# A change to a kernel

A Trainium2 kernel in Tile. Each change is traced through the code before it is run; then its result is given, and at the end why.

## The inputs

From the reference program:

~~~python
D_MODEL = 2048
BATCH = 1
SEQ = 256
DEPTH = 1
GRID_W = 64
WIN_H = 8
WIN_W = 16
Q_BLOCK = 128
HEAD_DIM = 128
NA_WIDTH = D_MODEL // 2
NA_HEADS = NA_WIDTH // HEAD_DIM
SSM_WIDTH = D_MODEL // 4
SSM_CH = 16
SSM_GROUPS = SSM_WIDTH // SSM_CH
SSM_STATE = 64
MEM_WIDTH = D_MODEL // 4
MEM_HEADS = 4
MEM_HEAD_DIM = MEM_WIDTH // MEM_HEADS
N_MEM = 256
MIX_WIDTH = NA_WIDTH + SSM_WIDTH + MEM_WIDTH
IN_WIDTH = 3 * NA_WIDTH + SSM_WIDTH + MEM_WIDTH
D_FF = 4 * D_MODEL
EPS = 1e-6
DT_MIN = 1e-3
DT_MAX = 1e-1
LAM_RE_MAX = -1e-4
kernel_name = "hybrid_natten_s5_memory_block"
_first_inputs = setup_inputs
_narrow_inputs = setup_inputs
~~~

The reference program's inputs, by name, type and shape:

~~~text
x: float32 [1, 256, 2048]
mem: float32 [1, 256, 2048]
norm_mix_pre: float32 [1, 2048]
w_in: float32 [1, 2048, 4096]
na_rpb: float32 [1, 8, 15, 31]
ssm_lam_re: float32 [1, 2, 32, 64]
ssm_lam_im: float32 [1, 2, 32, 64]
ssm_log_dt: float32 [1, 2, 32]
ssm_b_re: float32 [1, 2, 32, 64, 16]
ssm_b_im: float32 [1, 2, 32, 64, 16]
ssm_c_re: float32 [1, 2, 32, 16, 64]
ssm_c_im: float32 [1, 2, 32, 16, 64]
ssm_d: float32 [1, 32, 16]
w_glu: float32 [1, 512, 512]
b_glu: float32 [1, 512]
mem_norm: float32 [1, 2048]
w_mem_kv: float32 [1, 2048, 1024]
out_norm_na: float32 [1, 1024]
out_norm_ssm: float32 [1, 512]
out_norm_mem: float32 [1, 512]
w_out: float32 [1, 2048, 2048]
norm_mix_post: float32 [1, 2048]
norm_mlp_pre: float32 [1, 2048]
w_ff1: float32 [1, 2048, 8192]
w_ff2: float32 [1, 8192, 2048]
norm_mlp_post: float32 [1, 2048]
~~~

## The kernel

This version passes the check below. Parts that the changes do not touch are left out, as marked.

~~~python
import math
from contextlib import ExitStack
import numpy as np
import concourse.bass as bass
import concourse.tile as tile
from concourse import mybir
from concourse._compat import with_exitstack
from concourse.masks import make_identity
F32 = mybir.dt.float32
F32R = mybir.dt.float32r
I32 = mybir.dt.int32
AF = mybir.ActivationFunctionType
ALU = mybir.AluOpType
AX = mybir.AxisListType
PSUM = bass.MemoryType.PSUM
S = 256
D = 2048
KT = D // 128
DFF = 4 * D
GRID_W = 64
WIN_H = 8
WIN_W = 16
NAH = 8
MEMH = 4
EPS = 1e-6
LAM_RE_MAX = -1e-4
WSTEP, WROW = 576, 1248
NB = S // 4
LEV = 6
SCALE = 128 ** -0.5
MASKED = -3.0e38
WIN_K = 160
CH = 8
G1 = 6
HALF = DFF // 2 // 128
LASTK = 12
MARGIN = 200.0
LAG = (1200.0, 2600.0, 1600.0)
SH_V = 1e9
SH_G = 500.0
BACK_V, BACK_G, BACK_A, BACK_TREE = 2600.0, 4000.0, 3000.0, 1700.0
WARM0, WARM1 = 7, 10
SUM_LAG = 5000.0
LAM_BACK = 900.0
GLU_AT = 2
V_PRE, V_MEM, V_NA, V_SSM, V_MO, V_POST, V_MLP, V_BGLU, V_D, NV = 0, 16, 32, 40, 44, 48, 64, 80, 84, 88
def plan():
    p = []
    def k_outer(m, cols, rows=KT):
        for k in range(rows):
            p.extend((m, k, c) for c in cols)
    def out_outer(m, cols, ks):
        for c in cols:
            p.extend((m, k, c) for k in ks)
    k_outer("w_in", list(range(24, 28)) + list(range(28, 32)))
    k_outer("w_mem_kv", range(8), KT - 2)
    for cols in (range(4), range(4, 8)):
        for k in range(KT - 2, KT):
            p.extend(("w_mem_kv", k, c) for c in cols)
    for g in range(2):
        k_outer("w_in", range(16 + 4 * g, 20 + 4 * g))
        for h in range(4 * g, 4 * g + 4):
            out_outer("w_in", (h, 8 + h), range(KT))
    for ks in (range(12, 16), range(8), range(8, 12)):
        for o in range(4):
            if o == GLU_AT and len(ks) == 8:
                out_outer("w_glu", range(4), range(4))
            for k in ks:
                p.extend(("w_out", k, c) for c in range(4 * o, 4 * o + 4))
    for h in range(2):
        b = HALF * h
        if h == 0:
            k_outer("w_ff1", range(b, b + G1))
            out_outer("w_ff1", range(b + G1, b + HALF), range(KT))
        else:
            out_outer("w_ff1", range(b, b + HALF), range(KT))
        for o in range(4):
            for k in range(b, b + HALF):
                p.extend(("w_ff2", k, c) for c in range(4 * o, 4 * o + 4))
    assert len(p) % CH == 0
    return p
def stream(mats):
    p = plan()
    out = np.empty((len(p) // CH, 128, CH, 128), np.float32)
    flat = {n: w.reshape(w.shape[0] // 128, 128, w.shape[1] // 128, 128) for n, w in mats.items()}
    for i, (m, k, c) in enumerate(p):
        out[i // CH, :, i % CH, :] = flat[m][k, :, c, :]
    return out.reshape(len(p) // CH, 128, CH * 128)
@with_exitstack
def hybrid_kernel(ctx: ExitStack, tc: tile.TileContext, A: dict, out: bass.AP, dbg=None):
    nc = tc.nc
    ctx.enter_context(tc.manual_schedule())
    mult, add, sub = ALU.mult, ALU.add, ALU.subtract
    clk = dict(V=0.0, G=0.0, A=0.0, E=0.0)
    chain = [None, 0.0]
    def book(e, cost):
        t = max(clk[e], clk["E"])
        if chain[0] is not None and chain[0] != e:
            t = max(t, chain[1])
        clk[e] = t + cost
        if chain[0] is not None:
            chain[:] = [e, t + cost + MARGIN]
    class Engine:
        def __init__(self, e, raw):
            self.e, self.raw = e, raw
        def __getattr__(self, name):
            f = getattr(self.raw, name)
            e = self.e
            def call(o, *a, **kw):
                n = 1
                for d in o.shape[1:]:
                    n *= d
                if e == "E":
                    m = a[0].shape[-1]
                    if name == "transpose":
                        c = 110.0 if n == 128 else 50.0
                    elif a[0].dtype == F32R:
                        c = n * 0.4225
                    else:
                        c = max(n, 128) * 1.69 * (0.31 if m == 32 else 1.0 if m > 64 else 0.27) if n > 4 else 110.0
                elif name == "tensor_reduce":
                    c = 80 + 1.04 * a[0].shape[1] * a[0].shape[2]
                elif e == "A":
                    c = (205 + 0.83 * n + (80 if isinstance(kw.get("scale"), bass.AP) or "bias" in kw else 0)
                         + (186 if "accum_out" in kw else 0))
                elif e == "V":
                    c = (72 if n > 64 else 140) + n * {"tensor_copy": 0.52, "reciprocal": 8.0, "tensor_tensor_scan": 1.04,
                                   "tensor_scalar": 0.76, "memset": 0.3}.get(name, 1.04)
                else:
                    c = 155 + n * {"tensor_scalar": 0.9, "memset": 0.0, "tensor_copy": 1.6}.get(name, 2.1)
                if e == "V" and n > 64 and name == "tensor_tensor" and any(
                        abs(x.ap[-1][0]) >= 4 for x in (o, a[0]) if x.ap[-1][1] > 1):
                    c += 0.9 * n
                book(e, c)
                return f(o, *a, **kw)
            return call
    V, G, ACT, PE = (Engine(e, r) for e, r in zip("VGAE", (nc.vector, nc.gpsimd, nc.scalar, nc.tensor)))
    const = ctx.enter_context(tc.tile_pool(name="const", bufs=1))
    wpool = ctx.enter_context(tc.tile_pool(name="wpool", bufs=3))
    small = ctx.enter_context(tc.tile_pool(name="small", bufs=4))
    ps = ctx.enter_context(tc.tile_pool(name="ps", bufs=1, space=PSUM))
    def acc():
        return ps.tile([128, 512], F32, name="acc", tag="bank", bufs=6)
    def att():
        return ps.tile([128, 512], F32, name="att", tag="bank", bufs=6)
    def big():
        return ps.tile([128, 1024], F32, name="big", tag="big", bufs=1)
    def tt(eng, o, a, b, op):
        eng.tensor_tensor(o, a, b, op=op)
    def stt(o, a, s, b, op0, op1):
        V.scalar_tensor_tensor(o, a, s, b, op0=op0, op1=op1)
    def ts(o, a, s1, op0, s2=None, op1=None, eng=None):
        if op1 is None:
            (eng or V).tensor_scalar(o, a, s1, None, op0=op0)
        else:
            (eng or V).tensor_scalar(o, a, s1, s2, op0=op0, op1=op1)
    def act(o, i, f=AF.Copy, **kw):
        ACT.activation(o, i, f, **kw)
    def split_task(h, l, src, g):
        act(h, src, AF.Copy, scale=g)
        yield
        stt(l, src, g, h.bitcast(F32), mult, sub)
    def split(h, l, src, g):
        act(h, src, AF.Copy, scale=g)
        stt(l, src, g, h.bitcast(F32), mult, sub)
    BD2 = const.tile([128, 2, 6, 128], F32, name="BD2")
    V.memset(BD2.rearrange("p a b c -> p (a b c)"), 0.0)
    BD = BD2[:, 0]
    vecs = const.tile([128, NV], F32, name="vecs")
    nc.scalar.dma_start(vecs, A["vecs"])
    dummy = small.tile([128, 2], F32, name="dummy", bufs=1)
    act(dummy, BD[:, 0, 0:2], AF.Exp)
    lam = const.tile([128, 3, 32], F32, name="lam")
    nc.scalar.dma_start(lam, A["lam"])
    def keep_warm(p, n):
        for _ in range(n):
            PE.matmul(p[:, 0:128], BD[:, 0, :], BD[:, 1, :], start=True, stop=True, skip_group_check=True)
    keep_warm(acc(), WARM0)
    ident = const.tile([128, 128], F32, name="ident")
    make_identity(nc, ident)
    ones = const.tile([128, 2], F32, name="ones")
    G.memset(ones, 1.0)
    mhalf = const.tile([128, 2], F32, name="mhalf")
    G.memset(mhalf, -0.5)
    pmask = const.tile([128, 2], F32, name="pmask")
    V.tensor_reduce(pmask, ident.rearrange("p (a j c) -> p j a c", a=4, j=2), axis=AX.XY, op=add)
    def col(base, i=0):
        return vecs[:, base + i:base + i + 1]
    tasks = []
    BACK = dict(V=BACK_V, G=BACK_G, A=BACK_A, v=BACK_TREE)
    def spawn(gen, pri=1, uses="VA", after=None):
        i = sum(1 for t in tasks if t[0] <= pri)
        tasks.insert(i, [pri, gen, clk[after] + MARGIN + LAG[min(pri, 2)] if after else clk["E"], uses])
        return gen
    def live(gen):
        return any(t[1] is gen for t in tasks)
    def step(t):
        chain[:] = ["", clk["E"]]
        try:
            more = next(t[1])
            t[2] = (clk["E"] if more is True or not chain[0] else
                    chain[1] + (LAG[min(t[0], 2)] if more else LAG[0] if t[0] <= 1 else 0.0))
        except StopIteration:
            tasks[:] = [u for u in tasks if u is not t]
            more = False
        chain[0] = None
        return more is True
    no_tree = [False]
    def tick():
        for t in list(tasks):
            more = t[2] <= clk["E"] and not (no_tree[0] and t[3] == "v")
            while more and all(clk[e.upper()] - clk["E"] < BACK[e] for e in t[3]):
                more = step(t)
    def drain(g, enough=lambda: False):
        while live(g) and not enough():
            me = next(t for t in tasks if t[1] is g)
            was = dict(clk)
            clk["E"] = max(clk["E"], me[2])
            step(me)
            if clk == was:
                for t in list(tasks):
                    if t is not me:
                        step(t)
                if clk == was:
                    clk["E"] += 500.0
    def after(ns):
        t = clk["E"] + ns
        while clk["E"] < t:
            yield
    def wait_for(g):
        while live(g):
            yield
    def done(e):
        t = clk[e] + MARGIN
        while clk["E"] < t:
            yield
    wsrc = A["w"]
    NCHUNK = wsrc.shape[0]
    AHEAD, PREF = 2, 3
# ... lines 240 to 250 left out
    def cuts(c):
        return [0, 256, 512, CH * 128] if c == 0 else [0, CH * 128]
    def w_dma(upto):
        while W.nd <= min(upto, NCHUNK - 1):
            c = W.nd
            for f in before_dma.pop(c, ()):
                f()
            W.raw[c] = wpool.tile([128, CH * 128], F32, name="wraw", tag="wraw", bufs=3)
            for a, b in zip(cuts(c), cuts(c)[1:]):
                nc.sync.dma_start(W.raw[c][:, a:b], wsrc[c][:, a:b])
            W.nd += 1
    def conv_high(c):
        w_dma(c)
        for f in before_conv.pop(c, ()):
            f()
        keep = LASTK // 2 if c >= NCHUNK - LASTK // 2 else 0
        W.con[c] = tuple((hold[0] if keep else wpool).tile([128, CH * 128], F32R, name=n, tag=n, bufs=keep or 3)
                         for n in ("wh", "wl"))
        if c:
            act(W.con[c][0], W.raw[c])
    def conv_low(c):
        h, l = W.con[c]
        r = W.raw.pop(c)
        for a, b in zip(cuts(c), cuts(c)[1:]):
            if c == 0:
                act(h[:, a:b], r[:, a:b])
            tt(V, l[:, a:b], r[:, a:b], h[:, a:b].bitcast(F32), sub)
        W.end[c] = max(clk["A"], clk["V"])
        w_dma(c + PREF)
    def w_conv(upto):
        while W.nv <= min(upto, NCHUNK - 1):
            conv_high(W.nv)
            conv_low(W.nv)
            W.nv += 1
# ... lines 285 to 300 left out
    def mm3(o, wh, wl, xh, xl, start, stop):
        PE.matmul(o, wh, xh, start=start, stop=False, skip_group_check=True)
        PE.matmul(o, wh, xl, start=False, stop=False, skip_group_check=True)
        PE.matmul(o, wl, xh, start=False, stop=stop, skip_group_check=True)
    def mm_tok(o, fh, fl, wh, wl, start, stop):
        PE.matmul(o, fh, wh, start=start, stop=False, skip_group_check=True)
        PE.matmul(o, fh, wl, start=False, stop=False, skip_group_check=True)
        PE.matmul(o, fl, wh, start=False, stop=stop, skip_group_check=True)
    def rms(srcs, inv, name, bank=att, bcast=True, root=None, copy=True):
        v = small.tile([128, 2], F32, name="rv", tag="rv")
# ... lines 311 to 320 left out
        r = const.tile([128, 2], F32, name="rs_" + name)
        (root or rsqrt)(r, v)
        if not copy:
            keep_warm(p, WARM1)
# ... lines 325 to 334 left out
        b = const.tile([128, 256], F32, name="rb_" + name, tag="rb", bufs=3)
# ... lines 336 to 338 left out
    def run(g):
        while True:
            try:
                next(g)
            except StopIteration as e:
                return e.value
    def rsqrt(r, v):
        h = small.tile([128, 2], I32, name="rh", tag="rh")
        y = small.tile([128, 2], F32, name="ry", tag="ry")
        t = small.tile([128, 2], F32, name="rt", tag="rt")
        ts(h, v.bitcast(I32), 1, ALU.logical_shift_right)
        ts(y.bitcast(I32), h, -1.0, mult, 1597463007.0, add)
        ts(v, v, 0.5, mult)
        for i in range(3):
            tt(V, t, y, y, mult)
            stt(t, t, 1.0 if i < 2 else -1.0, v, mult, mult)
            stt(r if i == 2 else y, t, -1.5 if i < 2 else 1.5, y, add, mult)
    def rsqrt_pool(r, v):
        n = v.shape[1]
        y = small.tile([128, 2], F32, name="ry", tag="ry")[:, 0:n]
        t = small.tile([128, 2], F32, name="rt", tag="rt")[:, 0:n]
        tt(G, y, v, mhalf[:, 0:n], ALU.pow)
        tt(V, t, y, y, mult)
        stt(t, t, -0.5, v, mult, mult)
        stt(r, t, 1.5, y, add, mult)
    A1 = ExitStack()
    A2 = ExitStack()
    a1 = A1.enter_context(tc.tile_pool(name="a1", bufs=1, side="left"))
    a2 = A2.enter_context(tc.tile_pool(name="a2", bufs=1, side="right"))
    xH = a1.tile([128, KT, 256], F32R, name="xH", tag="x16", bufs=2)
    xL = a1.tile([128, KT, 256], F32R, name="xL", tag="x16", bufs=2)
    xst, mst = {}, {}
    sums = {}
    def x_in(k0, k1):
        q = k0 // 8
        if q not in xst:
            xst[q] = a2.tile([128, 8, 256], F32, name="xst", tag="AB", bufs=2)
        nc.sync.dma_start(xst[q][:, k0 - 8 * q:k1 - 8 * q, :], A["xT"][:, k0:k1, :])
    def m_in(q):
        mst[q] = a1.tile([128, 4, 256], F32, name="mst", tag="xst", bufs=2)
        nc.sync.dma_start(mst[q], A["memT"][:, 4 * q:4 * q + 4, :])
    def sumsq(name, src, eng=None, **kw):
        if name not in sums:
            sums[name] = a1.tile([128, 256], F32, name="sum_" + name, tag="sums", bufs=2)
            act(sums[name], src, AF.Square, **kw)
            return
        q = a1.tile([128, 256], F32, name="sq", tag="sq", bufs=2)
        act(q, src, AF.Square, **kw)
        tt(G, sums[name], sums[name], q, add)
    def x_prep(k):
        src = xst[k // 8][:, k % 8, :]
        split(xH[:, k, :], xL[:, k, :], src, col(V_PRE, k))
    tokst, part = {}, {}
    TOK = D // 2
    def tok_in(name, i):
        tokst[name, i] = a1.tile([128, TOK], F32, name="tokst", tag="v", bufs=2)
        t, h = i // 2, i % 2
        nc.sync.dma_start(tokst[name, i], A[name][:, t, h * TOK:(h + 1) * TOK])
    def tok_sum(name, i):
        if name not in part:
            part[name] = small.tile([128, 2, 2], F32, name="part_" + name, bufs=1)
        t, h = i // 2, i % 2
        q = tokst.pop((name, i))
        act(q, q, AF.Square, accum_out=part[name][:, t, h:h + 1])
    memS = {}
    def m_prep(k):
        src = mst[k // 4][:, k % 4, :]
        m = a1.tile([128, 2, 256], F32R, name="memS", tag="asb", bufs=4)
        memS[k] = m
        split(m[:, 0, :], m[:, 1, :], src, col(V_MEM, k))
    def at(table, c, f, *a):
        table.setdefault(c, []).append(lambda: f(*a))
    for k in range(KT):
        c = k if k < 2 else 1 + k // 2
# ... lines 413 to 425 left out
    def t32(name):
        return const.tile([128, 32], F32, name=name)
    lr, th, lbr, lbi, cfr, cfi = (t32(n) for n in ("lr", "th", "lbr", "lbi", "cfr", "cfi"))
    pw = a2.tile([128, LEV, 3, 32], F32, name="pw")
    def s32(name):
        return small.tile([128, 32], F32, name=name, tag=name, bufs=1)
    def gs(eng, o, a, s1, op0, s2=None, op1=None):
        if s2 is None and eng is G:
            s2, op1 = 0.0, add
        lam_ops[eng.e].append(lambda: ts(o, a, s1, op0, s2, op1, eng=eng))
    def gt(eng, o, a, b, op):
        lam_ops[eng.e].append(lambda: tt(eng, o, a, b, op))
    def gst(eng, o, a, c, b, op0, op1):
        if eng is V:
            lam_ops["V"].append(lambda: stt(o, a, c, b, op0, op1))
        else:
            u = s32("u")
            gs(G, u, a, c, op0)
            gt(G, o, u, b, op1)
    def horner(eng, p, x, cs):
        gs(eng, p, x, cs[0], mult)
        for c in cs[1:]:
            gst(eng, p, p, c, x, add, mult)
    def nearest(eng, k, x, f):
        gs(eng, k, x, f, mult, 12582912.0, add)
        gs(eng, k, k, -12582912.0, add)
    def minus(eng, r, x, k, parts):
        for i, c in enumerate(parts):
            gst(eng, r, k, -c, x if i == 0 else r, mult, add)
    def exp32(o, x):
        t, n, r = s32("et"), s32("ek"), s32("er")
        ni = small.tile([128, 32], I32, name="eni", tag="eni", bufs=1)
        gs(V, o, x, 88.0, ALU.min, -87.0, ALU.max)
        nearest(V, n, o, 1.4426950408889634)
        minus(V, r, o, n, (0.693359375, -2.12194440054690583e-4))
        gs(V, ni, n, 127.0, add, 8388608.0, mult)
        horner(V, t, r, [1.0 / math.factorial(i) for i in range(7, 0, -1)])
        gst(V, o, t, 1.0, ni.bitcast(F32), add, mult)
    lam_ops = dict(V=[], G=[])
    def lam_list():
        LR, LI, LD = lam[:, 0, :], lam[:, 1, :], lam[:, 2, :]
# ... lines 467 to 470 left out
        gt(V, th, LI, dt, mult)
        lam_ops["V"].append(lambda: spawn(lam_task("G"), 2, "G"))
        gs(V, lr, LR, LAM_RE_MAX, ALU.min)
        gt(V, mag, lr, dt, mult)
# ... lines 475 to 477 left out
        gt(V, den, den, dt, add)
        lam_ops["V"].append(lambda: V.reciprocal(den, den))
        lam_ops["V"].append(lambda: den_done.append(1))
        nearest(G, k, th, 2 / math.pi)
        minus(G, r, th, k, (1.5703125, 4.837512969970703125e-4, math.pi / 2 - 1.5703125 - 4.837512969970703125e-4))
# ... lines 483 to 512 left out
        gt(G, cfi, a, den, mult)
        lam_ops["G"].append(lambda: lam_done.append(1))
        pc, psn = lbr, lbi
        for l in range(-1, LEV):
# ... lines 517 to 524 left out
            pc, psn = a, b
        lam_ops["G"].append(lambda: pw_done.append(1))
    def lam_task(e):
        if e == "V":
            lam_list()
        else:
            yield from until(lambda: den_done)
        for f in lam_ops[e]:
            f()
            while clk[e] > clk["E"] + LAM_BACK:
                yield
    W0, CC, XS = {}, {}, {}
    def bcd(x, u0, n, k):
        return x[:, 8 * u0:8 * (u0 + n)][:, None, :, None].to_broadcast([128, 2, 8 * n, k])
    uT = a2.tile([128, 4, 256], F32, name="uT")
    U4 = a2.tile([128, 16, NB], F32, name="U4")
    loaded = {}
    def load_b(ut):
        W0[ut] = a2.tile([128, 2, 2, 4, 2, 16], F32, name="W0", tag="W0", bufs=2)
        raw = W0[ut].rearrange("p d c q j b -> p (d c q j b)")[:, 0:256]
        nc.sync.dma_start(raw, A["b"][:, ut])
        loaded[ut] = raw, clk["E"] + 6000.0
    def prep_b(ut):
        yield from until(lambda: ut in loaded and clk["E"] > loaded[ut][1])
        raw = loaded[ut][0]
        wf = a2.tile([128, WROW], F32, name="W", tag="W", bufs=1)
        def power(l):
            a, n = (3 - l) * 16, WSTEP + (2 * l - 3) * 16
            return (wf[:, a:a + 2 * n].rearrange("p (d x) -> p d x", d=2)[:, :, 0:512]
                    .rearrange("p d (n l b) -> p d n l b", n=8, l=4)[:, :, :, 0, :])
        par = a2.tile([128, 4, 2, 2, 4], F32, name="par", tag="par", bufs=1)
        for i, x in enumerate((cfr, cfi, lbr, lbi)):
            act(par[:, i], x[:, 8 * ut:8 * ut + 8].rearrange("p (d q) -> p d q", d=2)[:, :, None, :]
                .to_broadcast([128, 2, 2, 4]))
        yield from done("A")
        for l in range(4):
            o = power(l)
            src = power(l - 1) if l else raw.rearrange("p (d n b) -> p d n b", d=2, n=8)
            r_, i_ = (par[:, 2 * min(l, 1) + i].rearrange("p d c q -> p d (c q)")[:, :, :, None]
                      .to_broadcast([128, 2, 8, 16]) for i in range(2))
            t = a2.tile([128, 2, 8, 16], F32, name="pt", tag="pt", bufs=1)
            tt(V, t, src, i_, mult)
            tt(V, o, src, r_, mult)
            tt(V, o[:, :, 0:4], o[:, :, 0:4], t[:, :, 4:8], sub)
            tt(V, o[:, :, 4:8], o[:, :, 4:8], t[:, :, 0:4], add)
            yield True
        yield from done("V")
        for d in range(2):
            act(W0[ut][:, d].rearrange("p c q j b -> p (c q) j b"),
                power(0)[:, d][:, :, None, :].to_broadcast([128, 8, 2, 16]))
        w0_done.add(ut)
        if ut % 2 == 0:
            XS[ut // 2] = a2.tile([128, 2, 16, NB], F32, name="XS", tag="AB", bufs=2)
        yield from done("A")
        for d in range(2):
            wt = a2.tile([128, 2, 4, 64], F32, name="W1T", tag="W1T", bufs=2)
            p = att()
            for n in range(8):
                for j in range(2):
                    h = slice(64 * j, 64 * j + 64)
                    PE.matmul(p[h, 64 * n:64 * n + 64], wf[h, WSTEP * d + 64 * n:WSTEP * d + 64 * n + 64], ident[h, h],
                              start=True, stop=True, skip_group_check=True, tile_position=(64 * j, 64 * j))
            act(wt.rearrange("p c q m -> p (c q m)"), p)
            spawn(incr(ut, d, wt, clk["A"] + MARGIN + LAG[2]), 2, "A")
            yield True
    def incr(ut, d, wt, t0):
        yield from until(lambda: ssm_done and clk["E"] > t0 and (d == 0 or (ut, 0) in xs_part))
        p = att()
        X = p.rearrange("p (c q m) -> p c q m", c=2, q=4)
        for c in range(2):
            for q in range(4):
                for j in range(2):
                    h = slice(64 * j, 64 * j + 64)
                    PE.matmul(X[h, c, q, :], wt[h, c, q, :], U4[h, 4 * ut + q, :], start=True, stop=True,
                              skip_group_check=True, tile_position=(64 * j, 64 * j))
        c0 = 8 * (ut % 2) + 4 * d
        act(XS[ut // 2][:, :, c0:c0 + 4, ::-1 if d else 1], X)
        xs_part.add((ut, d))
        yield
    CCs = [a2.tile([128, 64, 32], F32, name="CC", tag=f"CC{i}") for i in range(2)]
    for t in CCs:
        G.memset(t.rearrange("p n b -> p (n b)"), 0.0)
    def prep_c(ut):
        cw = a2.tile([128, 4, 2, 8, 16], F32, name="Cw", tag="ps" if ut < 2 else "W", bufs=1)
        nc.sync.dma_start(cw[:, 0], A["c"][:, ut])
        yield from after(6000.0)
        act(cw[:, 0, 1], cw[:, 0, 1], AF.Copy, scale=-1.0)
        yield from done("A")
        for l in range(1, 4):
            C, L = cw[:, l - 1], cw[:, l]
            t = a2.tile([128, 2, 8, 16], F32, name="pt", tag="pt", bufs=1)
            tt(V, t, C, bcd(lbi, ut, 1, 16), mult)
            tt(V, L, C, bcd(lbr, ut, 1, 16), mult)
            tt(V, L[:, 0], L[:, 0], t[:, 1], add)
            tt(V, L[:, 1], L[:, 1], t[:, 0], sub)
            yield True
        yield from done("V")
        for j in range(2):
            h = slice(64 * j, 64 * j + 64)
            act(CCs[ut % 2][h, :, 16 * j:16 * j + 16], cw[h].rearrange("p l c q b -> p (l c q) b"))
        CC[ut] = CCs[ut % 2].rearrange("p (l c q) b -> p l c q b", l=4, c=2)
    def k0(ut):
        p = att()
        cc = CC[ut]
        for d in range(2):
# ... lines 630 to 635 left out
        BD = BD2[:, ut % 2]
# ... lines 637 to 643 left out
    def tree(g):
        X = XS[g]
        cols = slice(16 * g, 16 * g + 16)
        for up, l in [(1, l) for l in range(LEV)] + [(0, l) for l in range(LEV - 2, -1, -1)]:
            h = 1 << l
            d0 = 2 * h - 1 if up else 3 * h - 1
            n = len(range(d0, NB, 2 * h))
            dst, src = X[:, :, :, d0::2 * h], X[:, :, :, d0 - h:NB - h:2 * h]
            t = a2.tile([128, 2, 16, NB // 2], F32, name="ps", tag="ps", bufs=1)[:, :, :, 0:n]
            tt(V, t, src[:, ::-1], pw[:, l, 0:2, cols][:, :, :, None].to_broadcast([128, 2, 16, n]), mult)
# ... lines 654 to 660 left out
        yield from done("V")
    yg = U4.rearrange("p (u q) n -> p u (q n)", u=4)
    yHL = {}
    def ssm_out(ut):
        p = att()
        BD = BD2[:, ut % 2]
        for n, (m, i, k, o) in enumerate(((0, 0, 3, 0), (3, 1, 3, 1), (1, 0, 2, 1), (4, 2, 2, 1), (2, 0, 1, 2),
                                          (5, 3, 1, 1))):
            for q in range(4 if k == 1 else 1):
                r, pos = (slice(32 * q, 32 * q + 32), dict(tile_position=(0, 32 * q))) if k == 1 else (slice(0, 128), {})
                PE.matmul(p[r, o * NB:(o + k) * NB], BD[:, m, r], uT[:, ut, i * NB:(i + k) * NB], start=(n == 0),
                          stop=False, skip_group_check=True, **pos)
        H = XS[ut // 2]
        for i in range(4):
            for d in range(2):
                l = (i + 1) % 4 if d == 0 else (4 - i) % 4
                for c in range(2):
                    for q in range(4):
                        h = H[:, c, 8 * (ut % 2) + 4 * d + q, :]
                        if d == 0:
                            o0, h = (1, h[:, 0:NB - 1]) if l else (0, h)
                        else:
                            o0, h = (0, h[:, NB - 2::-1]) if l else (0, h[:, ::-1])
                        n = NB - 1 if l else NB
                        PE.matmul(p[32 * q:32 * q + 32, i * NB + o0:i * NB + o0 + n], CC[ut][:, l, c, 4 * d + q, :],
                                  h, start=False, stop=(i == 3 and d == 1 and c == 1), skip_group_check=True,
                                  tile_position=(0, 32 * q))
        y = uT[:, ut, :]
        t = a2.tile([128, 256], F32, name="gt", tag="gt", bufs=1)
        stt(y, y, col(V_D, ut), p[:, 0:256], mult, add)
# ... lines 691 to 698 left out
        yield
        yield from until(lambda: (3, 1) in xs_part)
        stt(yg[:, ut, :].rearrange("p (c r) -> p r c", c=16), t.rearrange("p (r c) -> p r c", c=16), 1.0,
            y.rearrange("p (r c) -> p r c", c=16), add, mult)
        if dbg:
            dbg(f"y{ut}", y)
        yield
    ssm_done = []
    prepc, k0s, trees, out_done, w0_done, xs_part = (set() for _ in range(6))
    lam_done, pw_done, den_done = [], [], []
    def until(f):
        while not f():
            yield
    def b_task():
        yield from until(lambda: lam_done)
        for ut in range(4):
            yield from prep_b(ut)
    def c_task():
        yield from until(lambda: lam_done)
        for ut in range(4):
            yield from until(lambda: ut < 2 or ut - 2 in out_done and (3, 1) in xs_part)
            yield from prep_c(ut)
            prepc.add(ut)
    def tree_task():
        for g in range(2):
            yield from until(lambda: pw_done and (2 * g + 1, 1) in xs_part and len(prepc) >= 2)
            yield from tree(g)
            trees.add(g)
    def k0_task():
        for ut in range(4):
            yield from until(lambda: ut in prepc and ut in w0_done and (ut < 2 or ut - 2 in out_done))
            yield from done("A")
            yield from after(LAG[2])
            yield from k0(ut)
            k0s.add(ut)
            if ut < 2:
                load_b(ut + 2)
    def ssm_task():
        for ut in range(4):
            yield from until(lambda: ut // 2 in trees and ut in k0s)
            yield from ssm_out(ut)
        yield from ssm_fin()
    def ssm_fin():
        yHL["H"] = a2.tile([128, 4, 256], F32R, name="yH", tag="AB", bufs=2)
        yHL["L"] = a2.tile([128, 4, 256], F32R, name="yL", tag="AB", bufs=2)
        half = const.tile([128, 1], F32, name="half")
        V.memset(half, 0.5)
        for ut in range(4):
            yield from split_task(yHL["H"][:, ut, :], yHL["L"][:, ut, :], yg[:, ut, :], half)
    def att_task(qk, vt, bias, hl, name, gcol):
        q, k = qk[:, 0, :], qk[:, 1, :]
        p = att()
        n = 256 if bias is None else WIN_K
        P = a1.tile([128, 2, 256], F32, name="P", tag="asb", bufs=4)
        if n < 256:
            G.memset(P[:, 0, n:256], 0.0)
        for t in range(2):
            PE.matmul(p[:, t * 256:t * 256 + n], q[:, t * 128:(t + 1) * 128], k[:, t * (256 - n):t * (256 - n) + n],
                      start=True, stop=True, skip_group_check=True)
        if bias is None:
            ts(P.rearrange("p a b -> p (a b)"), p, -SCALE, mult)
        else:
            stt(P[:, :, 0:n], p.rearrange("p (a b) -> p a b", a=2)[:, :, 0:n], -SCALE, bias, mult, sub)
        Pf = P.rearrange("p a b -> p (a b)")
        P = P[:, :, 0:n]
        mn = small.tile([128, 2], F32, name="mn", tag="mn")
        sm = small.tile([128, 2], F32, name="sm", tag="sm")
        V.tensor_reduce(mn, P, axis=AX.X, op=ALU.min)
        for t in range(2):
            act(P[:, t, :], P[:, t, :], AF.Exp, bias=mn[:, t:t + 1], scale=-1.0, accum_out=sm[:, t:t + 1])
        yield
        V.reciprocal(sm, sm)
        yield
        for t in range(2):
            act(P[:, t, :], P[:, t, :], AF.Copy, scale=sm[:, t:t + 1])
        yield PE
        p = att()
        for kt in range(2):
            for t in range(2):
                o, k0 = kt * n + t * 128, t * n + kt * 128
                PE.transpose(p[:, o:o + 128], Pf[:, k0:k0 + 128], ident)
        PT = a1.tile([128, 2, 256], F32, name="PT", tag="asb", bufs=4)
        PT = PT[:, :, 0:n]
        act(PT, p.rearrange("p (a b) -> p a b", a=2)[:, :, 0:n])
        yield PE
        p = att()
        for kt in range(2):
            PE.matmul(p[:, kt * (256 - n):kt * (256 - n) + n], vt[:, kt, :], PT[:, kt, :], start=(kt == 0),
                      stop=(kt == 1), skip_group_check=True)
        if gcol is None:
            act(hl, p[:, 0:256])
        else:
            act(hl[0], p[:, 0:256], AF.Copy, scale=gcol)
        sumsq(name, p[:, 0:256])
        yield
        if gcol is not None:
            stt(hl[1], p[:, 0:256], gcol, hl[0].bitcast(F32), mult, sub)
            yield
    for ut in range(2):
        at(before_dma, 5 + ut, load_b, ut)
    spawn(lam_task("V"), 2, "V")
    spawn(b_task(), 3, "VA")
    spawn(c_task(), 3, "VA")
    spawn(k0_task(), 3, "VA")
    spawn(tree_task(), 4, "v")
    st = spawn(ssm_task(), 5, "GA")
    st_rx = {}
    def rx_task():
        st_rx["t"], st_rx["b"] = yield from rms(part["xt"], 1.0 / D, "x")
    pu = big()
    pq = [att(), att()]
    def g0out(o):
        return pu[:, o * 256:(o + 1) * 256] if o < 4 else pq[(o - 4) // 2][:, (o % 2) * 256:(o % 2) * 256 + 256]
    for k in range(KT):
        if k == 13:
            rx = spawn(rx_task(), pri=1)
        for o in range(8):
            wh, wl = take(1)
            mm3(g0out(o), wh, wl, xH[:, k, :], xL[:, k, :], start=(k == 0 and o % 2 == 0), stop=(k == KT - 1))
    qkm = a1.tile([128, MEMH, 2, 256], F32, name="qkm")
    drain(rx)
    def g0_evac():
        b = st_rx["b"]
        for j in range(2):
            tt(V, qkm[:, 2 * j:2 * j + 2, 0, :], pq[j].rearrange("p (a b) -> p a b", a=2),
               b[:, None, :].to_broadcast([128, 2, 256]), mult)
        yield
        for u in range(4):
            tt(V, uT[:, u].rearrange("p (r c) -> p c r", c=16),
               pu[:, u * 256:(u + 1) * 256].rearrange("p (c r) -> p c r", c=16), b.rearrange("p (c r) -> p c r", c=16),
               mult)
        yield
        for q in range(4):
            for j in range(2):
                for i in range(4):
                    r = 64 * j + 16 * i
                    nc.sync.dma_start(U4[r:r + 16, q:16:4, :],
                                      uT[32 * q + 16 * j:32 * q + 16 * j + 16, :, i * NB:(i + 1) * NB])
        yield from after(6000.0)
        ssm_done.append(1)
        if dbg:
            dbg("uT", uT.rearrange("p a b -> p (a b)"))
        yield
    ge = spawn(g0_evac(), pri=1)
    def rm_task():
        st_rx["mt"], st_rx["mb"] = yield from rms(part["mt"], 1.0 / D, "m")
    pk = [acc(), acc()]
    pv = [acc(), acc()]
    def mem_k(k):
        for o in range(4):
            wh, wl = take(1)
            m = memS[k]
            mm3(pk[o // 2][:, (o % 2) * 256:(o % 2) * 256 + 256], wh, wl, m[:, 0, :], m[:, 1, :],
                start=(k == 0 and o % 2 == 0), stop=(k == KT - 1))
    def mem_v(k):
        wh, wl = take(4)
        m = memS[k]
        for t in range(2):
            s = slice(t * 128, (t + 1) * 128)
            mm_tok(pv[t], m[:, 0, s], m[:, 1, s], wh, wl, start=(k == 0), stop=(k == KT - 1))
    for k in range(KT):
        if k == 10:
            rm = spawn(rm_task(), pri=1)
        if k < KT - 2:
            mem_k(k)
            mem_v(k)
    for f in (mem_k, mem_v):
        for k in range(KT - 2, KT):
            f(k)
    drain(ge)
    drain(rm)
    pool_share[0] = True
    mixm = a1.tile([128, 2, MEMH, 256], F32R, name="mixm", tag="mix")
    yna = a1.tile([128, NAH, 256], F32, name="yna")
    rsX, rbX = st_rx["t"], st_rx["b"]
    memt = []
    vm = a1.tile([128, 2, 512], F32, name="v", tag="v", bufs=2)
    for j in range(2):
        tt(V, qkm[:, 2 * j:2 * j + 2, 1, :], pk[j].rearrange("p (a b) -> p a b", a=2),
           st_rx["mb"][:, None, :].to_broadcast([128, 2, 256]), mult)
    for t in range(2):
        act(vm[:, t, :], pv[t], AF.Copy, scale=st_rx["mt"][:, t:t + 1])
    def mem_task():
        for h in range(MEMH):
            yield from att_task(qkm[:, h], vm[:, :, h * 128:(h + 1) * 128], None, (mixm[:, 0, h, :], mixm[:, 1, h, :]),
                                "mo", col(V_MO, h))
        yield from after(SUM_LAG)
        st_rx["mo"], _ = yield from rms([sums["mo"]], 1.0 / 512, "mo", bcast=False)
    mt = spawn(mem_task(), pri=1, after="V")
    naT = []
    biasT = {}
    def load_bias(h):
        biasT[h] = a1.tile([128, 2, WIN_K], F32, name="bias", tag="xst", bufs=2)
        nc.sync.dma_start(biasT[h], A["bias"][h])
    for g in range(2):
        pv2 = [acc(), acc()]
        for k in range(KT):
            wh, wl = take(4)
            for t in range(2):
                s = slice(t * 128, (t + 1) * 128)
                mm_tok(pv2[t], xH[:, k, s], xL[:, k, s], wh, wl, start=(k == 0), stop=(k == KT - 1))
        vt = a1.tile([128, 2, 512], F32, name="v", tag="v", bufs=2)
        for t in range(2):
            act(vt[:, t, :], pv2[t], AF.Copy, scale=rsX[:, t:t + 1])
        for h in range(4 * g, 4 * g + 4):
            load_bias(h)
            pp = acc()
            for j in range(2):
                for k in range(KT):
                    no_tree[0] = j == 1 and k >= KT - CH
                    wh, wl = take(1)
                    mm3(pp[:, j * 256:(j + 1) * 256], wh, wl, xH[:, k, :], xL[:, k, :], start=(k == 0),
                        stop=(k == KT - 1))
            no_tree[0] = False
            qk = a1.tile([128, 2, 256], F32, name="qk", tag="qk", bufs=2)
            tt(V, qk, pp.rearrange("p (a b) -> p a b", a=2), rbX[:, None, :].to_broadcast([128, 2, 256]), mult)
            hh = h % 4
            naT.append(spawn(att_task(qk, vt[:, :, hh * 128:(hh + 1) * 128], biasT[h], yna[:, h, :], "na", None),
                             pri=1, after="V"))
    drain(mt)
    acc1 = a1.tile([128, 2, D], F32, name="acc1", tag="x16", bufs=2)
    mixn = a1.tile([128, 2, NAH, 256], F32R, name="mixn", tag="x16", bufs=2)
    na_done = set()
    def na_fin():
        for h in range(NAH):
            yield from wait_for(naT[h])
            yield from split_task(mixn[:, 0, h, :], mixn[:, 1, h, :], yna[:, h, :], col(V_NA, h))
            na_done.add(h)
    def na_rms():
        yield from wait_for(nf)
        yield from after(SUM_LAG)
        st_rx["na"], _ = yield from rms([sums["na"]], 1.0 / 1024, "na", bcast=False)
    nf = spawn(na_fin(), pri=1)
    nr = spawn(na_rms(), pri=1)
    def out_group(mh, ml, n, ready=lambda k: None):
        po = [acc(), acc()]
        for k in range(n):
            ready(k)
            wh, wl = take(4)
            for t in range(2):
                s = slice(t * 128, (t + 1) * 128)
                mm_tok(po[t], mh[:, k, s], ml[:, k, s], wh, wl, start=(k == 0), stop=(k == n - 1))
        return po
    def quarter(o):
        return slice(o * 512, (o + 1) * 512)
    for o in range(4):
        po = out_group(mixm[:, 0], mixm[:, 1], 4)
        for t in range(2):
            act(acc1[:, t, quarter(o)], po[t], AF.Copy, scale=st_rx["mo"][:, t:t + 1])
    mixs = {}
    def head(h):
        drain(nf, lambda: h in na_done)
    def glu():
        yH, yL = yHL["H"], yHL["L"]
        pz = [acc(), acc()]
        for o in range(4):
            for k in range(4):
                wh, wl = take(1)
                mm3(pz[o // 2][:, (o % 2) * 256:(o % 2) * 256 + 256], wh, wl, yH[:, k, :], yL[:, k, :],
                    start=(k == 0), stop=(k == 3))
        def fin():
            hb = const.tile([128, 4], F32, name="hb")
            ts(hb, vecs[:, V_BGLU:V_BGLU + 4], 0.5, mult)
            g4 = const.tile([128, 4], F32, name="g4")
            ts(g4, vecs[:, V_SSM:V_SSM + 4], 0.25, mult)
            m = a1.tile([128, 2, 4, 256], F32R, name="mixs", tag="mix")
            mixs["H"], mixs["L"] = m[:, 0], m[:, 1]
            for o in range(4):
                t = a2.tile([128, 256], F32, name="gt", tag="gt", bufs=1)
# ... lines 968 to 974 left out
            if dbg:
                dbg("ys", yg.rearrange("p a b -> p (a b)"))
        return spawn(fin(), pri=0)
    def post1(o, po):
        yield from wait_for(nr)
        for t in range(2):
            a = acc1[:, t, quarter(o)]
            stt(a, po[t], st_rx["na"][:, t:t + 1], a, mult, add)
        yield
    gl = None
    for o in range(4):
# ... lines 986 to 988 left out
        if o == 2:
            drain(nr)
        p1 = spawn(post1(o, out_group(mixn[:, 0], mixn[:, 1], NAH, head)), 1)
    drain(p1)
    drain(gl)
    A2.close()
    X1 = ExitStack()
    x1 = X1.enter_context(tc.tile_pool(name="xp", bufs=1, side="right")).tile([128, 2, D], F32, name="x1")
    def load_x1(o, t):
        nc.sync.dma_start(x1[:, t, quarter(o)], A["xt"][:, t, quarter(o)])
    for i in range(8):
        if i < 2:
# ... lines 1001 to 1004 left out
    s1 = small.tile([128, 2, 4], F32, name="s1", bufs=1)
    gpost = {}
    def load_post(o):
        gpost[o] = a1.tile([128, 512], F32, name="gpost", tag="xst", bufs=2)
        nc.sync.dma_start(gpost[o], A["post"][:, quarter(o)].to_broadcast([128, 512]))
    for o in range(2):
        load_post(o)
    r1, v1 = (small.tile([128, 2], F32, name=n, bufs=1) for n in ("r1", "v1"))
    def evac2(t, c, p):
        a = acc1[:, t, c]
        stt(a, p, st_rx["s"][:, t:t + 1], a, mult, add)
    def square2(t, c, total):
        a = acc1[:, t, c]
        q = a1.tile([128, 512], F32, name="sq2", tag="asb", bufs=4)[:, c.start % 512:(c.stop - 1) % 512 + 1]
        act(q, a, AF.Square, accum_out=total)
    def post2(o, po):
        for t in range(2):
            evac2(t, quarter(o), po[t])
        yield
        for t in range(2):
            square2(t, quarter(o), s1[:, t, o:o + 1])
            a = acc1[:, t, quarter(o)]
            tt(G, a, a, gpost[o], mult)
        if o < 2:
            load_post(o + 2)
        yield
    pt = []
    for o in range(3):
        po = out_group(mixs["H"], mixs["L"], 4)
        pt.append(spawn(post2(o, po), 1))
    W.cap = W.cur + 2
    ws = [take(4) for _ in range(4)]
    sx = small.tile([128, 1], F32, name="sx", bufs=1)
    parts = ((0, slice(1536, 2048), s1[:, 0, 3:4]), (1, slice(1536, 1792), s1[:, 1, 3:4]), (1, slice(1792, 2048), sx))
    pl = []
    for t, c, _ in parts:
# ... lines 1041 to 1043 left out
        for k, (wh, wl) in enumerate(ws):
            mm_tok(p[:, b], mixs["H"][:, k, s], mixs["L"][:, k, s], wh[:, b], wl[:, b], start=(k == 0), stop=(k == 3))
        pl.append(p[:, b])
    for g in pt:
        drain(g)
# ... lines 1049 to 1054 left out
    V.tensor_reduce(v1, s1, axis=AX.X, op=add)
# ... lines 1056 to 1058 left out
    B = ExitStack()
    bp = B.enter_context(tc.tile_pool(name="bp", bufs=1, side="right"))
    hs = bp.tile([128, KT, 2, 256], F32R, name="hs")
    hT = {}
    def x1_part(c):
        for t in range(2):
            if c.stop <= 256:
                stt(x1[:, t, c], acc1[:, t, c], r1[:, t:t + 1], x1[:, t, c], mult, add)
            else:
                if c.start >= 1536:
                    stt(acc1[:, t, c], acc1[:, t, c], r1[:, t:t + 1], gpost[3][:, c.start - 1536:c.stop - 1536], mult, mult)
                else:
                    act(acc1[:, t, c], acc1[:, t, c], AF.Copy, scale=r1[:, t:t + 1])
                tt(G, x1[:, t, c], x1[:, t, c], acc1[:, t, c], add)
    def h_turn(k):
        p = att()
        for t in range(2):
            PE.transpose(p[:, t * 128:(t + 1) * 128], x1[:, t, k * 128:(k + 1) * 128], ident)
        hT[k] = p
    def h_high(k):
        act(hs[:, k, 0, :], hT[k][:, 0:256], AF.Copy, scale=col(V_MLP, k))
    def h_low(k):
        stt(hs[:, k, 1, :], hT[k][:, 0:256], col(V_MLP, k), hs[:, k, 0, :].bitcast(F32), mult, sub)
    def h_prep(k):
        h_turn(k)
        h_high(k)
        h_low(k)
    def ff1(p, wh, wl, k, start, stop):
        PE.matmul(p[:, 0:512], wh, hs[:, k].rearrange("p a b -> p (a b)"), start=start, stop=False,
                  skip_group_check=True)
        PE.matmul(p[:, 256:512], wl, hs[:, k, 0, :], start=False, stop=stop, skip_group_check=True)
# ... lines 1090 to 1106 left out
    for k in range(KT):
# ... lines 1108 to 1110 left out
        for o in range(G1):
            wh, wl = take(1)
            if k == 0:
                PE.matmul(pg[o][:, 0:256], wh, hs[:, k, 0, :], start=True, stop=False, skip_group_check=True)
                low.append((wh, wl))
            else:
                ff1(pg[o], wh, wl, k, False, k == KT - 1)
# ... lines 1118 to 1125 left out
    C = ExitStack()
    cp = C.enter_context(tc.tile_pool(name="cp", bufs=1, side="left"))
    fH = cp.tile([128, HALF, 256], F32R, name="fH", tag="fH")
    fL = cp.tile([128, HALF, 256], F32R, name="fL", tag="fL")
    facc = cp.tile([128, 2, D], F32, name="facc")
    g3t = {}
    def load_g3(o):
        g3t[o] = cp.tile([128, 512], F32, name="g3", tag="g3", bufs=2)
        nc.sync.dma_start(g3t[o], A["g3"][:, o * 512:(o + 1) * 512].to_broadcast([128, 512]))
    fs = small.tile([128, 2, 4], F32, name="fs", bufs=1)
    def f_evac(p, o):
        r, f = (cp.tile([128, 512], F32, name=n, tag=n, bufs=2)[:, 0:256] for n in ("fr", "ff"))
        act(r, p[:, 0:256])
        tt(V, r, r, p[:, 256:512], add)
        stt(f, r, 0.0, r, ALU.max, mult)
        yield
        act(fH[:, o, :], f)
        tt(V, fL[:, o, :], f, fH[:, o, :].bitcast(F32), sub)
    def g1_evac():
        for o in range(G1):
            yield from f_evac(pg[o], o)
            yield
    s3 = small.tile([128, 2, 4], F32, name="s3", bufs=1)
    def x1_task():
        for o in range(4):
            for t in range(2):
                q = cp.tile([128, 512], F32, name="ff", tag="ff", bufs=2)
                act(q, x1[:, t, quarter(o)], AF.Square, accum_out=s3[:, t, o:o + 1])
            yield
        V.tensor_reduce(vb, s3, axis=AX.X, op=add)
        ts(vb, vb, 1.0 / D, mult, EPS, add)
        rsqrt_pool(rt, vb)
    rt, r22, r24, vb, v, y, tn, r = (small.tile([128, 2], F32, name=n, bufs=1)
                                 for n in ("rt2", "r22", "r24", "vb", "fv", "fy", "ft", "fr2"))
    def fin_pre():
        load_g3(3)
        tt(V, r22, rt, rt, mult)
        stt(r24, r22, 1.0 / D, r22, mult, mult)
        V.tensor_reduce(vb, fs[:, :, 0:3], axis=AX.X, op=add)
        tt(V, vb, vb, r24, mult)
        ts(vb, vb, EPS, add)
    def fin(t, p):
        s = slice(t, t + 1)
        f, q = (cp.tile([128, 512], F32, name=n, tag=n, bufs=2) for n in ("fr", "ff"))
# ... lines 1170 to 1177 left out
        for o in range(4):
            c = slice(o * 512, (o + 1) * 512)
            stt(facc[:, t, c], facc[:, t, c] if o < 3 else f, r[:, s], x1[:, t, c], mult, add)
            nc.sync.dma_start(out[t, :, c], facc[:, t, c])
    fe = []
    ge = spawn(g1_evac(), 2)
    for half in range(2):
        o0 = G1 if half == 0 else 0
        for o in range(o0, HALF):
# ... lines 1187 to 1191 left out
            for k in range(KT):
                wh, wl = take(1)
                ff1(pp, wh, wl, k, k == 0, k == KT - 1)
            fe.append(spawn(f_evac(pp, o), 1))
        drain(fe[-1])
        if half == 0:
            xt = spawn(x1_task(), 3, "VA")
        else:
            drain(xt)
            B.close()
            E = ExitStack()
            hold.append(E.enter_context(tc.tile_pool(name="hp", bufs=1, side="right")))
        for o in range(4):
# ... lines 1205 to 1212 left out
            held = {}
            s0, s1 = o < 3 or half == 0, o < 3 or half == 1
            for k in range(HALF):
                wh, wl = take(4)
# ... lines 1217 to 1230 left out
            if o < 3:
                for t in range(2):
                    if half == 0:
                        act(facc[:, t, c], po[t])
                    else:
                        tt(V, facc[:, t, c], po[t], facc[:, t, c], add)
                        q = cp.tile([128, 512], F32, name="ff", tag="ff", bufs=2)
                        act(q, facc[:, t, c], AF.Square, accum_out=fs[:, t, o:o + 1])
                        tt(G, facc[:, t, c], facc[:, t, c], g3t[o][:, :], mult)
        if half == 0:
            fH = cp.tile([128, HALF, 256], F32R, name="fH", tag="fH")
            fL = cp.tile([128, HALF, 256], F32R, name="fL", tag="fL")
# ... lines 1243 to 1245 left out
PERM = np.arange(S).reshape(4, 16, 4).transpose(1, 2, 0).reshape(S)
assert GRID_W == 64
def arrange(inputs):
    I = {k: np.asarray(v) for k, v in inputs.items()}
    f = lambda n: I[n][0]
    def fmajor(a):
        return np.ascontiguousarray(a.T.reshape(KT, 128, a.shape[0]).transpose(1, 0, 2))
    def cols(v):
        return v.reshape(-1, 128).T
    A = {}
# ... lines 1256 to 1265 left out
    def per_state(v):
        return v.reshape(2, 4, 4, 2, 64).transpose(3, 4, 1, 0, 2).reshape(128, 32)
# ... lines 1268 to 1270 left out
    def blocks(re, im, axis):
        return np.stack([a.reshape(2, 4, 4, 2, 64, 16).transpose(3, 4, 1, 0, 2, 5).reshape(128, 4, 2, 4, 16)
                         for a in (re, im)], axis=axis)
# ... lines 1274 to 1292 left out
def kernel(**inputs):
# ... lines 1294 to 1297 left out
    A = {k[3:-5]: nc.dram_tensor(k, v.shape, mybir.dt.from_np(v.dtype), kind="ExternalInput").ap()
         for k, v in arrays.items()}
    out = nc.dram_tensor("out_0_dram", (2, 128, D), F32, kind="ExternalOutput").ap()
# ... lines 1301 to 1308 left out
~~~

## The check

Each version is built for the chip and then run in the instruction-level simulator with its race detector on. The run must end, and the outputs must be finite and agree with the reference within bounds. A version can fail by a data race, a semaphore race, a deadlock, NaN or inf, wrong values, a read of memory that it has not written, or a refusal by the build. The simulator fills memory that was never written with NaN and refuses most reads of bytes that still belong to an earlier tile. Tile gives a tile its slot at its first write; tiles of one tag take their slots in the order in which the code first writes them, while other ready work may be reordered; a deadlock over slots is found when the kernel is built. The race detector takes semaphore waits and drains, with what follows from them, as order. Queue order serves between TensorE's matmuls and transposes, except in the row-tile case below; on another engine it does not order a compute instruction's write after an earlier compute instruction's read, whatever the distance. It also counts as data races, when nothing orders them, two engines on one PSUM bank and 32-partition quadrant, reads included; two matmuls from different row tiles of one tiling mode into one bank and quadrant; and two Pool instructions in which different Q7 cores both read or both write the same 16 partitions, the cores being counted from each operand's start partition. A wait on an engine's compute instruction covers its earlier compute instructions. Most reads of SBUF or PSUM bytes last written under another tensor's name are refused, padding included.

## Change 1, to the kernel above

~~~diff
--- before.py
+++ after.py
@@ -40,6 +40,7 @@
 SH_G = 500.0
 BACK_V, BACK_G, BACK_A, BACK_TREE = 2600.0, 4000.0, 3000.0, 1700.0
 WARM0, WARM1 = 7, 10
+SHIFT_LAG = 14000.0
 SUM_LAG = 5000.0
 LAM_BACK = 900.0
 GLU_AT = 2
@@ -139,6 +140,7 @@
     wpool = ctx.enter_context(tc.tile_pool(name="wpool", bufs=3))
     small = ctx.enter_context(tc.tile_pool(name="small", bufs=4))
     ps = ctx.enter_context(tc.tile_pool(name="ps", bufs=1, space=PSUM))
+    dram = ctx.enter_context(tc.tile_pool(name="dram", bufs=1, space=bass.MemoryType.DRAM))
     def acc():
         return ps.tile([128, 512], F32, name="acc", tag="bank", bufs=6)
     def att():
@@ -817,6 +819,17 @@
             mm3(g0out(o), wh, wl, xH[:, k, :], xL[:, k, :], start=(k == 0 and o % 2 == 0), stop=(k == KT - 1))
     qkm = a1.tile([128, MEMH, 2, 256], F32, name="qkm")
     drain(rx)
+    def shift():
+        ud = dram.tile([128, 16, NB], F32, name="ud")
+        for q in range(4):
+            for j in range(2):
+                r = 32 * q + 16 * j
+                nc.sync.dma_start(ud[64 * j:64 * j + 64, q:16:4, :].rearrange("(i b) u n -> b u i n", i=4),
+                                  uT[r:r + 16].rearrange("p u (i n) -> p u i n", i=4))
+                yield from after(1300.0)
+        nc.sync.dma_start(U4, ud)
+        yield from after(SHIFT_LAG)
+        ssm_done.append(1)
     def g0_evac():
         b = st_rx["b"]
         for j in range(2):
@@ -828,14 +841,7 @@
                pu[:, u * 256:(u + 1) * 256].rearrange("p (c r) -> p c r", c=16), b.rearrange("p (c r) -> p c r", c=16),
                mult)
         yield
-        for q in range(4):
-            for j in range(2):
-                for i in range(4):
-                    r = 64 * j + 16 * i
-                    nc.sync.dma_start(U4[r:r + 16, q:16:4, :],
-                                      uT[32 * q + 16 * j:32 * q + 16 * j + 16, :, i * NB:(i + 1) * NB])
-        yield from after(6000.0)
-        ssm_done.append(1)
+        spawn(shift(), 2, "V")
         if dbg:
             dbg("uT", uT.rearrange("p a b -> p (a b)"))
         yield
@@ -914,7 +920,7 @@
             tt(V, qk, pp.rearrange("p (a b) -> p a b", a=2), rbX[:, None, :].to_broadcast([128, 2, 256]), mult)
             hh = h % 4
             naT.append(spawn(att_task(qk, vt[:, :, hh * 128:(hh + 1) * 128], biasT[h], yna[:, h, :], "na", None),
-                             pri=1, after="V"))
+                             pri=1 if h < 6 else 0, after="V"))
     drain(mt)
     acc1 = a1.tile([128, 2, D], F32, name="acc1", tag="x16", bufs=2)
     mixn = a1.tile([128, 2, NAH, 256], F32R, name="mixn", tag="x16", bufs=2)
~~~

### Trace

1. The diff, hunk by hunk.
- Hunk 1: new constant `SHIFT_LAG = 14000.0`, used only in the schedule clock.
- Hunk 2: new pool `dram`, bufs=1, space DRAM.
- Hunk 3: new generator `shift()`: tile `ud` [128, 16, NB] F32 in DRAM; 8 DMAs from `uT` into `ud`; one DMA `ud` to `U4`; then `ssm_done.append(1)`.
- Hunk 4: the 32 SBUF-to-SBUF DMAs, `after(6000.0)` and `ssm_done.append(1)` leave `g0_evac`; `spawn(shift(), 2, "V")` replaces them.
- Hunk 5: attention tasks of heads 6 and 7 get `pri=0`; this touches emission order on tags `bank`, `asb`, `sq`, `sums`, `mn`, `sm`.

2. Shapes. NB = 64. `uT` is [128, 4, 256], `U4` [128, 16, 64]. Destination `ud[64j:64j+64, q:16:4, :]` is [64, 4, 64]; `"(i b) u n -> b u i n"` with i=4 gives [16, 4, 4, 64]. Source `uT[r:r+16]` is [16, 4, 256], rearranged to [16, 4, 4, 64]. Both hold 16384 elements in the same order of dims.

3. Mapping against the removed loop. Old: `U4[64j+16i+b, q+4u, n] = uT[32q+16j+b, u, 64i+n]`. New: row (i b) of the slice is 64j+16i+b, so `ud[64j+16i+b, q+4u, n] = uT[32q+16j+b, u, 64i+n]`.
- q=0, j=0: r=0, rows 0..63, columns 0,4,8,12.
- q=1, j=1: r=48; b=3, i=2, u=1 takes `uT[51,1,128+n]` to `ud[99,5,n]`; the old loop had r=64+32=96, row 99, column 5.
- q=3, j=1: r=112, partitions 112..127, rows 64..127, columns 3,7,11,15.
The eight (q, j) pairs cover 128 × 16 × 64 elements once each, and `dma_start(U4, ud)` copies them one to one. The values agree.

4. Are the access patterns legal? The Trainium skill, "DMA: Bandwidth & Descriptors", warns that an SBUF-side pattern stepping partitions in a later dim mis-addresses, and that such blocking belongs on the DRAM side. Here the SBUF source has partitions only in dim 0; steps of u (256), i (64), n (1) stay in the row. The row-stepping dim i (16 × 1024 elements) is on DRAM `ud`. Destination steps: b 1024, u 256, i 16384, n 1, each element named once. Runs are 256 bytes, 256 per DMA over 16 engines, far under the descriptor limit. Both sides are F32, so no cast is asked of the sync queue. How many dims the builder accepts, the Trainium skill does not say; this remains a residual risk of refusal.

5. Is the read of `ud` ordered after its eight writers? The same skill page states that a shared queue does not order two DMAs, so a completion wait is needed; `after(1300.0)` only moves the emission clock. `ud` comes from `dram.tile(...)`, a pool tile of the context `tc`, and Tile derives read-after-write waits from the tile's access history. All eight writes are emitted before `dma_start(U4, ud)` inside one generator. The eight writers touch disjoint bytes. The tracked tile closes the suspicion.

6. Reads of `uT`. The four `tt(V, uT[:, u]...)` precede `spawn(shift())`, so all of `uT` is written under its name first. The later write is `stt(y, y, col(V_D, ut), ...)` in `ssm_out`, gated by `ut // 2 in trees`, which needs `(2g+1, 1) in xs_part`, set by `incr`, which needs `ssm_done`. That flag is set after all nine DMAs are emitted, so the overwrite follows the reads in emission order and gets its wait.

7. Reads and writes of `U4`. `incr` reads `U4[h, 4*ut+q, :]` only after `ssm_done`, now set behind the fill DMA. The reuse as `yg` waits on `(3, 1) in xs_part`. The removed block carried only `after(6000.0)` and the flag; both have replacements. `drain(ge)` no longer covers the shift, but code after it uses `qkm` and `uT`, written in `g0_evac`.

8. Does `shift` finish? `tick` steps it while the V backlog is under `BACK_V`; `drain` steps all other tasks and advances `clk["E"]` by 500 when nothing moves. The printed `drain(gl)` follows `glu`, which reads `yHL`; the lines 986 to 988 before it are left out. In `drain`, `clk["E"]` advances by 500 whenever nothing moves, so `after` always expires.

9. The later `ssm_done`. Before: about 6000 after the evacuation. Now: 8 × 1300 + 14000 = 24400 at least. Tag `W1T` has bufs=2. `prep_b(0)` writes slots for d=0 and d=1; `prep_b(1)` writes a third `wt` on ACT, whose slot is freed by the matmuls of `incr(0,0)`. If the third write were emitted before `incr(0,0)`, could a cycle form? `prep_b(1)` is gated by `loaded`, `lam_done` and four V rounds, not by `ssm_done`. The write `act(wt, p)` would wait for PE to run `incr(0,0)`'s matmuls; these need `U4` (DMA, independent of ACT's `wt` write), the first `wt`, and a `bank` slot. A reader must be traced before its tile is released, and Tile builds releases from all accessors after tracing. Tile may reorder ready work, but `manual_schedule()` could pin order; what it pins is not printed. Timing: the SSM preparation depends on the serial lambda chain of many V then G operations paced by `LAM_BACK`, starting only as ticks allow, with V loaded by weight splitting. Group 0 takes 128 × 3 × 108 ≈ 41500 on the PE clock, so `ssm_done` moves from about 50000 to about 68000. Whether `prep_b(1)` reaches its `wt` before that cannot be formed from the printed lines. A slot deadlock is possible, not shown.

10. Priority 0 for h = 6, 7. `spawn` inserts them ahead of priority 1, with start `LAG[0]` = 1200 instead of 2600, and resumption lag 1200. Could head 6 overtake head 5? A head's projection is 32 × 3 × 108 ≈ 10400 apart; a task has about five resumptions of 1200 to 2600 plus work, so overlap of two heads exists, with each holding `P` and `PT`: at most 4 of `asb` bufs=4. Head 5 leads by 10400 and has passed its transposes, freeing `P`. Faster heads shorten their hold on `qk` and bias slots (bufs=2).

11. Order dependence of results. `sumsq("na")` creates the sum on the first call (head 0) and adds later ones in any order; only rounding changes. `na_fin` waits on `naT[h]` per head before reading `yna[:, h, :]`; `na_rms` waits on `nf`. Each `att()` takes its own bank tile, so no two engines share a bank unguarded.

12. Space. SBUF and PSUM are unchanged; `ud` takes 512 KiB of DRAM.

13. Weighing. No fault is certain. Possible ones, in the order met: a refusal of the four-dim DMA, a slot deadlock on `W1T` or `bank` from the delayed flag, a race on `ud`. The riskiest new access is `nc.sync.dma_start(U4, ud)`, closed by `ud = dram.tile(...)` being a tracked tile written completely beforehand. The version is expected to pass.

Verdict before the run: it passes the check (chance of passing: 70 in 100).

### Result

The version deadlocked.

~~~text
DeadlockException: Deadlock detected!
Tile W1T_1503 (needed by I-1521, InstActivation from kernel.py::136) is waiting for a slot of tag 'W1T' (without tag= or offset=, a tile's tag is its name) of pool 'a2' (bufs=2); all of that tag's slots are held by W1T_1205, W1T_1224.
Tile att_1589 (needed by I-1590, InstMatmult from kernel.py::136) is waiting for a slot of tag 'bank' of pool 'ps' (bufs=6); all of that tag's slots are held by acc_1554, acc_1555, acc_853, acc_854, att_1504, att_1523.
Tile wraw_1560 (needed by I-1561, InstDMACopy from kernel.py::262) is waiting for a slot of tag 'wraw' (without tag= or offset=, a tile's tag is its name) of pool 'wpool' (bufs=3); all of that tag's slots are held by wraw_1415, wraw_1446, wraw_1494.
If the tiles on a line above must be live at the same time, raise bufs= for their tag or give some of them another tag.
  line 1307, in kernel: with tile.TileContext(nc) as tc:
~~~

## Trying a fix

Step 9 names the cycle left open there: `W1T_1503`, written by ACT's I-1521, is `prep_b(1)`'s tile; `W1T_1205` and `W1T_1224` are `prep_b(0)`'s, awaiting `incr`. Moving `ssm_done` behind `SHIFT_LAG` set it off. The third tile must be emitted after `incr(0, 0)`.

~~~diff
--- before.py
+++ after.py
@@ -580,4 +580,5 @@
         yield from done("A")
         for d in range(2):
+            yield from until(lambda: ut == 0 or (ut - 1, d) in xs_part)
             wt = a2.tile([128, 2, 4, 64], F32, name="W1T", tag="W1T", bufs=2)
             p = att()
~~~

`xs_part` gains `(ut - 1, d)` only after that tile's matmuls are emitted, so each `W1T` slot's release no longer stands behind the ACT write that wants it. The `bank` and `wraw` waits should go with it. No space is added. `incr` never waits on a later `prep_b`, and `w0_done` is set before the gate, so no task cycle arises. Remaining risks are the later emission of SSM work among the `bank` users and the DRAM copies, which have not yet run. Chance of passing: 77 in 100.

The patched version passed the check.

The run confirms that gating each later `wt` on `(ut - 1, d) in xs_part` removes the slot cycle, and the `bank` and `wraw` waits with it; the patched version was not run on a chip. The patch cures the fault: two `W1T` slots already put each later copy into `wt` behind matmuls of `incr`, and the gate puts the transposes before that copy there too. That the third tile "must be emitted after `incr(0, 0)`" is too strict: this is one cure, and the message itself offers a larger `bufs=`. It gives up emitting the transposes of `prep_b(1)` while `shift` is pending. The DRAM route and the head priorities passed together with it.

## Why change 1 failed

A tag's slot is freed only after the last access to its tile, here the matmuls of `incr`; the message and the code show it. The Trainium skill, "PSUM — Partial Sum Buffer", states that ScalarE's queue is strict FIFO and that matmuls run in program order, and the message fits a build that keeps this order under `manual_schedule()`, whose rules are not printed. The stuck copy then holds up the ACT work behind it, and `att_1589`, which fits the tile of `incr(0, 0)`, finds all six banks held. In the passing kernel only the earlier `ssm_done` likely protected these lines.

On a chip. The build stops while the instructions are being ordered, so no program exists and nothing reaches a chip.

The trace in hindsight. Step 9 named the place but ended "A slot deadlock is possible, not shown", and step 13 then forecast a pass. Step 9 listed "a `bank` slot" among the needs of `incr(0,0)` without counting banks: the stuck `act(wt..., p)` itself holds `p`, `yield True` lets d=1 take a second bank, and `pv` and `pv2` likely take four more, making six. Step 7 weighed the loss of `drain(ge)` by data alone: before the change that drain ended with `ssm_done` set, ahead of `pv2`; now the flag may come after `pv2` has its banks.

It had noted that `prep_b(1)` is not gated by `ssm_done`. Four `wt` tiles for two slots, with `load_b` for ut=0 and 1 issued at chunks 5 and 6, left timing as the only guard, and the change moved it by at least 18400 on the schedule clock. Its "about 68000" is likely early, since `tick` also gates `shift` on the V backlog. Step 13 closed on the `ud` read as the riskiest new access and did not follow up the slot cycle that it had listed; the four-dim DMA, the `ud` read and the priority change stand unchanged in the patched version, which passes.

To carry over. When a change delays the flag that releases a consumer task, check that the producer of the tiles it frees is gated on that consumer, or has slots for all it can emit meanwhile, or leaves the consumer able to run while it waits. Count the PSUM banks that the blocked producer and the work held up behind it keep, against those the consumer needs.
